# A change to a kernel

A Trainium2 kernel in Tile. Each change is traced through the code before it is run; then its result is given, and at the end why.

## The inputs

From the reference program:

~~~python
D_MODEL = 1024
BATCH = 1
SEQ = 512
DEPTH = 2
GRID_W = 64
CTX_LEN = 256
EPS = 1e-6
D_LRU = 384
LRU_BLOCKS = 6
LRU_BLOCK_DIM = D_LRU // LRU_BLOCKS
LRU_CONV = 4
LRU_C = 8.0
MLA_HEADS = 6
MLA_NOPE = 64
MLA_ROPE = 32
MLA_V = 64
MLA_Q_RANK = 384
MLA_KV_RANK = 256
MLA_SCALE = (MLA_NOPE + MLA_ROPE) ** -0.5
ROPE_PAIRS = MLA_ROPE // 4
ROPE_THETA = 10000.0
ATTN_BLOCK = 128
D_HY = 256
HY_CONV = 3
HY_ORDER = 2
HY_BANDS = 8
HY_EMB = 1 + 2 * HY_BANDS
HY_FFN = 64
D_MIX = D_LRU + MLA_HEADS * MLA_V + D_HY
D_IN = 2 * D_LRU + MLA_Q_RANK + MLA_KV_RANK + MLA_ROPE + 3 * D_HY
IN_SPLITS = [D_LRU, 2 * D_LRU, 2 * D_LRU + MLA_Q_RANK,
             2 * D_LRU + MLA_Q_RANK + MLA_KV_RANK,
             2 * D_LRU + MLA_Q_RANK + MLA_KV_RANK + MLA_ROPE]
PEER_HEADS = 8
PEER_NKEYS = 128
PEER_EXPERTS = PEER_NKEYS * PEER_NKEYS
PEER_DQ = 256
PEER_TOPK = 16
PEER_BLOCK = 128
kernel_name = "hybrid_rglru_mla_hyena_peer_prefix_dit"
F32 = jnp.float32
~~~

The reference program's inputs, by name, type and shape:

~~~text
x: float32 [1, 512, 1024]
c: float32 [1, 1024]
ctx: float32 [1, 256, 1024]
c_ctx: float32 [1024]
w_mod: float32 [2, 1024, 6144]
b_mod: float32 [2, 6144]
norm1_g: float32 [2, 1024]
norm2_g: float32 [2, 1024]
w_in: float32 [2, 1024, 2208]
w_out: float32 [2, 1024, 1024]
lru_conv_w: float32 [2, 4, 384]
lru_conv_b: float32 [2, 384]
lru_wr: float32 [2, 2, 6, 64, 64]
lru_br: float32 [2, 2, 384]
lru_wi: float32 [2, 2, 6, 64, 64]
lru_bi: float32 [2, 2, 384]
lru_lambda: float32 [2, 2, 384]
mla_q_norm_g: float32 [2, 384]
mla_wqb: float32 [2, 384, 576]
mla_kv_norm_g: float32 [2, 256]
mla_wkvb: float32 [2, 256, 768]
hy_conv_w: float32 [2, 3, 768]
hy_conv_b: float32 [2, 768]
hy_f_w1: float32 [2, 17, 64]
hy_f_b1: float32 [2, 64]
hy_f_w2: float32 [2, 64, 64]
hy_f_b2: float32 [2, 64]
hy_f_w3: float32 [2, 64, 1024]
hy_f_freq: float32 [2, 64]
hy_decay: float32 [2, 4, 256]
hy_skip: float32 [2, 2, 256]
peer_wq: float32 [2, 1024, 2048]
peer_keys: float32 [2, 2, 128, 128]
peer_u: float32 [2, 16384, 1024]
peer_v: float32 [2, 16384, 1024]
final_g: float32 [1024]
~~~

## The kernel

This version passes the check below. Parts that the changes do not touch are left out, as marked.

~~~python
import math
from contextlib import ExitStack, contextmanager, nullcontext
import numpy as np
import concourse.bass as bass
import concourse.tile as tile
from concourse import mybir
# ... lines 7 to 12 stand in the diff
ALU = mybir.AluOpType
AX = mybir.AxisListType
PSUM = bass.MemoryType.PSUM
DRAM = bass.MemoryType.DRAM
D = 1024
KD = 8
LX = 512
LC = 256
DEPTH = 2
EPS = 1e-6
HEADS = 6
NKEY = 128
# ... lines 25 to 37 left out
ALL, LO, HI = slice(0, 128), slice(0, 64), slice(64, 128)
COLS = {}
# ... lines 40 to 44 left out
NCOLS = _n
# ... lines 46 to 50 left out
    def w(self, name, shape=(128, 512)):
        return self.pool.tile(list(shape), F32, name=name, tag="w", bufs=self.nw)
    def S(self, name, shape=(128, 1024)):
        return self.pool.tile(list(shape), F32, name=name, tag="S", bufs=self.nS)
class Kern:
# ... lines 56 to 58 left out
    def pool(self, name, bufs=1, side="left", **kw):
        return self.tc.tile_pool(name=name, bufs=bufs, side=side, reuse_waits="tile", **kw)
    @contextmanager
    def prio(self, level):
        tc = self.tc
        old, outer = tc.cur_priority, self.level
        if level == outer:
            yield
            return
        tc.cur_priority, self.level = level * 100000 + self.at.get(level, 0), level
        yield
# ... lines 70 to 72 left out
    def banks(self, name, side="left", w=2, S=0):
        with self.tc.tile_pool(name="ps_" + name, bufs=1, space=PSUM, side=side, reuse_waits="tile") as pool:
            yield Banks(pool, w, S)
    def rstd(self, pool, ms, tag, rows=ALL):
        nc = self.nc
        m, y, t = (pool.tile([128, 1], F32, name=tag + n, bufs=2) for n in "myt")
        ms, mr, yr, tr = ms[rows], m[rows], y[rows], t[rows]
        nc.scalar.activation(yr, ms, AF.Sqrt, bias=self.epst[rows], scale=1.0 / D)
        nc.vector.tensor_scalar(mr, ms, -0.5 / D, -0.5 * EPS, op0=ALU.mult, op1=ALU.add)
        nc.vector.reciprocal(yr, yr)
        nc.vector.scalar_tensor_tensor(tr, yr, mr, yr, op0=ALU.mult, op1=ALU.mult)
        nc.vector.scalar_tensor_tensor(yr, tr, 1.5, yr, op0=ALU.add, op1=ALU.mult)
# ... lines 85 to 88 left out
    def mm(self, ps, ws, xs, start, stop):
        passes = ((0, 0),) if len(xs[0]) == 1 else ((1, 0), (0, 1), (0, 0))
        for n, (i, j) in enumerate(passes):
            for p, w, x in zip(ps, ws, xs):
                self.nc.tensor.matmul(p, w[i], x[j], start=start and n == 0, stop=stop and n == len(passes) - 1)
    def run(self):
        tc, nc, a = self.tc, self.nc, self.a
        with ExitStack() as es:
            pp = self.pp = es.enter_context(self.pool("persist"))
            dp = es.enter_context(tc.tile_pool(name="scratch", bufs=1, space=DRAM))
            self.ident = pp.tile([128, 128], F32, name="ident")
            nc.sync.dma_start(self.ident, a["ident"])
# ... lines 101 to 107 left out
            self.cols = pp.tile([128, DEPTH, NCOLS], F32, name="cols")
            nc.sync.dma_start(self.cols, a["cols"])
            self.scc = pp.tile([128, KD, 2], F32, name="scc")
            nc.sync.dma_start(self.scc, a["cc"])
            nc.scalar.activation(self.scc, self.scc, AF.Silu)
            self.iota = pp.tile([128, 128], F32, name="iota")
            nc.gpsimd.iota(self.iota, pattern=[[1, 128]], base=0, channel_multiplier=0,
                           allow_small_or_imprecise_dtypes=True)
            self.iotab = pp.tile([128, 128, 8], F16, name="iotab")
            for q in range(8):
                nc.vector.tensor_copy(self.iotab[:, :, q], self.iota)
            self.scaled = {}
            for v in (1, 128, -1, -2, -4, -16):
                self.scaled[v] = pp.tile([128, 128], F16, name=f"eye{v}")
                nc.scalar.mul(self.scaled[v], self.ident, float(v))
            self.starts = pp.tile([128, 16, 8], F16, name="starts")
            for r, (p0, _) in enumerate(PAIRS):
                nc.vector.memset(self.starts[:, r, :], float(p0))
            self.rows = dp.tile([DEPTH, 4, 2, D], F32, name="rows")
            self.spec = {}
            for l in range(DEPTH):
                for L in ((LX, LC) if l == 0 else (LX,)):
                    self.spec[l, L] = dp.tile([L // 128, 128, 2, 3, 256], F32, name=f"spec{l}_{L}")
            self.modcol = [pp.tile([128, 2, 2, 2, KD], F32, name=f"modcol{l}") for l in range(DEPTH)]
# ... lines 132 to 139 left out
    def schedule(self):
        a = self.a
        with ExitStack() as er:
            ec = ExitStack()
            self.context(ec, 0)
            with self.banks("ctx0", "right", w=2, S=1) as ps, ExitStack() as e0:
                md = e0.enter_context(self.pool("mod", side="right"))
                pm = e0.enter_context(self.banks("mod", "right", w=1))
                fl = e0.enter_context(self.pool("flt"))
                pf = e0.enter_context(self.banks("flt", "left", w=2, S=1))
                with self.prio(1), ExitStack() as e:
                    self.filters(fl, pf, 0, LC)
                    self.modulation(md, pm, 0, 0, 2)
                    st = self.front(e, ps, ps, 0, 1, 1, side="right")
# ... lines 154 to 158 left out
            self.gp = er.enter_context(self.pool("gath", side="right"))
            with self.prio(1), self.banks("rc", "right", w=2) as ps:
                gc = self.route(ps, 0, 1, "GG", side="right")
            with self.banks("x0", "left", w=2, S=2) as ps:
                with ExitStack() as e:
                    with self.prio(3):
                        pr = e.enter_context(self.banks("x0b", "right", w=2))
                        st = self.front(e, ps, pr, 0, 0, 3, split=False)
                        ex = ExitStack()
                        self.back(ps, pr, 0, 0, st, ex)
                ec.close()
            with self.prio(6):
                self.gtile_u(0, gc[0])
# ... lines 172 to 178 stand in the diff
                self.gtile_v(0, 1, 1, gc[1])
            with ExitStack() as ec, ExitStack() as e:
                self.context(ec, 1)
                ps = e.enter_context(self.banks("x1", "left", w=2, S=2))
                pr = e.enter_context(self.banks("x1b", "right", w=2))
                with self.prio(3):
                    st = self.front(e, ps, pr, 1, 0, 4, ctx=True)
# ... lines 186 to 192 stand in the diff
                    self.gtile_v(1, 0, i, gx[i])
    def col(self, l, name, i=0, p=128):
        o, _ = COLS[name]
        return self.cols[:p, l, o + i:o + i + 1]
    def dump(self, name, src):
        if self.dbg is not None and name in self.dbg:
            self.nc.sync.dma_start(self.dbg[name], src)
    def modulation(self, sp, ps, l, p0, p1):
        for _ in self.modparts(sp, ps, l, p0, p1, 4):
            pass
# ... lines 203 to 242 stand in the diff
        return t
    def load_split(self, pool, name, src, bufs=2, bufh=2, parts=1):
        n = KD // parts
        if parts > 2:
            raw = pool.tile([128, KD, 128], F32, name=name, bufs=bufs)
            self.nc.sync.dma_start(raw, src)
        out = []
        for q in range(parts):
            if parts > 2:
                part = raw[:, q * n:(q + 1) * n, :]
            else:
                part = pool.tile([128, n, 128], F32, name=name, bufs=bufs)
                self.nc.sync.dma_start(part, src[:, q * n:(q + 1) * n, :])
            hi = pool.tile([128, n, 128], F32R, name=name + "h", bufs=bufh)
            lo = pool.tile([128, n, 128], F32R, name=name + "l", bufs=bufh)
            self.split(hi, lo, part)
            out += [(hi[:, k, :], lo[:, k, :], part[:, k, :]) for k in range(n)]
        return out
    def sin_layer(self, pool, psrc, l, bname, L, out):
# ... lines 262 to 265 left out
        nc.vector.tensor_scalar(arg, psrc, self.col(l, bname, 0, 64), fr, op0=ALU.add, op1=ALU.mult)
        nc.vector.tensor_scalar(n, arg, 1.0 / TWO_PI, RND, op0=ALU.mult, op1=ALU.add)
        nc.vector.tensor_scalar(n, n, RND, None, op0=ALU.subtract)
        nc.vector.scalar_tensor_tensor(arg, n, -TP_HI, arg, op0=ALU.mult, op1=ALU.add)
        nc.vector.scalar_tensor_tensor(arg, n, -TP_LO, arg, op0=ALU.mult, op1=ALU.add)
        nc.vector.tensor_scalar(arg, arg, 3.1415925, -3.1415925, op0=ALU.min, op1=ALU.max)
        nc.scalar.activation(out, arg, AF.Sin)
    def filters(self, sp, ps, l, L):
        nc, a = self.nc, self.a
        nt = L // 128
# ... lines 276 to 288 left out
        p1 = ps.w("fp1")[:64, :L]
        nc.tensor.matmul(p1, w1, z, start=True, stop=True)
        h1 = sp.tile([64, L], F32, name="fh1")
        self.sin_layer(sp, p1, l, "hb1", L, h1)
# ... lines 293 to 296 left out
        for o in range(2):
            sl = slice(o * 512, (o + 1) * 512)
# ... lines 299 to 302 left out
            for t in range(nt):
                e = sp.tile([128, 512], F32, name="fe", bufs=2)
                nc.scalar.activation(e, dec, AF.Exp, scale=tn[:, t:t + 1])
# ... lines 306 to 312 left out
            nc.scalar.activation(rs, fsum, AF.Sqrt, bias=self.epst)
# ... lines 314 to 326 left out
            A, B = ([ab[:, x, 0, k, :] for k in range(nh)] for x in range(2))
            Ad, Bd = ([ab[:, x, 1, k, :] for k in range(nh)] for x in range(2))
            first = (self.ones[0:1, :], B[0][0:1])
            for m in range(nt):
# ... lines 331 to 335 left out
                self.chain(p[:, 0, :], [(fr[:, k, :], (A if m < nh else B)[k]) for k in range(nh)]
                           + [first] * (m < nh))
# ... lines 338 to 341 left out
                if m == 0:
                    pn = ps.w("fp1")[0:1, :256]
                    self.chain(pn, [(ny, A[k]) for k in range(nh)] + [(self.ones[0:1, 0:1], first[1])])
                    nc.vector.tensor_copy(st[0:1, 2, :], pn)
                nc.sync.dma_start(self.spec[l, L][m, :, o], st)
    def chain(self, p, pairs):
        for i, (w, x) in enumerate(pairs):
            self.nc.tensor.matmul(p, w, x, start=(i == 0), stop=(i == len(pairs) - 1))
    def normed(self, sp, src, name, bufs):
# ... lines 351 to 355 left out
        nc.vector.tensor_scalar(xn, src, r, None, op0=ALU.mult)
        return xn
    def transposed(self, sp, ps, l, n, s, tiles, hT, rest=None):
        nc = self.nc
        mc = self.modcol[l]
        for i, t in enumerate(tiles):
# ... lines 362 to 367 left out
            for k0 in range(0, KD, 4):
                p = ps.w("ptr")
                for k in range(4):
                    nc.tensor.transpose(p[:, k * 128:(k + 1) * 128], x[:, (k0 + k) * 128:(k0 + k + 1) * 128], self.ident)
                ks = slice(k0, k0 + 4)
                m = min(max(hT[0].shape[2] - i * 128, 0), 128)
                o = i * 128 + m - hT[0].shape[2]
                if len(hT) == 2 and m:
                    raw = sp.tile([128, 4, 128], F32, name="hraw", bufs=2)
                else:
                    raw = hT[0][:, ks, i * 128:i * 128 + 128] if m else rest[:, ks, o:o + 128]
                for k in range(4):
                    kk = k0 + k
                    sh, sc = mc[:, n, 0, s, kk:kk + 1], mc[:, n, 1, s, kk:kk + 1]
                    dst, src = raw[:, k, :], p[:, k * 128:(k + 1) * 128]
                    if k == 3:
                        nc.vector.tensor_scalar(dst, src, sc, sh, op0=ALU.mult, op1=ALU.add)
                    else:
                        nc.scalar.activation(dst, src, AF.Identity, bias=sh, scale=sc)
                if len(hT) == 2 and m:
                    self.split(*(h[:, ks, i * 128:i * 128 + m] for h in hT), raw[:, :, :m])
                    if m < 128:
                        nc.scalar.copy(rest[:, ks, o:o + 128 - m], raw[:, :, m:])
            yield x
    def front(self, es, ps, pr, l, s, low, side="left", split=True, ctx=False):
# ... lines 393 to 395 left out
        mp = es.enter_context(self.pool("mix" + tg, side=side))
        st = {"side": side}
        st["cat"] = mp.tile([128, KD, L], F32, name="cat")
# ... lines 399 to 402 left out
        lp = st["lin"].enter_context(self.pool("lin" + tg, side="right"))
# ... lines 404 to 406 left out
        if ctx:
            sc = {"side": side, "xx": [lp.tile([128, LC], F32, name=f"cxx_{i}") for i in range(3)],
# ... lines 409 to 411 left out
        with ExitStack() as es2:
            hp = es2.enter_context(self.pool("hyc" + tg, side=side))
            hc = [hp.tile([128, L], F32, name=f"hc_{i}") for i in range(6)]
            with self.pool("win" + tg, side=side) as sp:
# ... lines 416 to 438 left out
                def parts(name, L):
                    return [sp.tile([128, KD, L], F32R if split else F32, name=f"{name}{i}") for i in range(1 + split)]
                hT = parts("hT", L)
                for _ in self.transposed(sp, ps, l, 0, s, range(L // 128), hT):
                    pass
# ... lines 444 to 479 left out
    def back(self, ps, pr, l, s, st, ex, mods=()):
        nc, a = self.nc, self.a
        nt = (LC if s else LX) // 128
        if ex:
            self.res[0] = ex.enter_context(self.pool(f"xs{l}", side="right")).tile([128, nt, D], F32, name="xs")
        cat = st["cat"]
        with self.pool(f"wo{l}{s}", side="right") as sp, ExitStack() as es2:
# ... lines 487 to 495 left out
            first, later = ((0, 1, 2, 6, 7), (3, 4, 5)) if l else (range(KD), ())
# ... lines 497 to 503 left out
            for t in range(nt):
                x = cat[:, :, t * 128:(t + 1) * 128]
                parts = [x]
                if l:
                    parts = [tp.tile([128, KD, 128], F32R, name=f"wcat{n}", bufs=2) for n in "hl"]
# ... lines 509 to 514 left out
                tmp = tp.tile([128, D], F32, name="wotmp", bufs=2)
# ... lines 516 to 525 left out
    def hyena(self, ps, l, s, hc, cat, side):
        nc, a = self.nc, self.a
        L = LC if s else LX
        nt = L // 128
        nh, H = nt // 2, L // 2
        P = list(range(nh)) + list(range(nt + nh, 2 * nt))
        Q = list(range(nh, nt + nh))
        with self.pool(f"hy{l}{s}", side=side) as sp:
# ... lines 534 to 545 left out
            for o in range(2):
# ... lines 547 to 562 left out
                A, B = ([tok[:, i * nh + k, :] for k in range(nh)] for i in range(2))
# ... lines 564 to 581 left out
                for c in range(2):
# ... lines 583 to 588 left out
                    for dst, src in ((y[:, :H + 1], pP[:, c * 512:c * 512 + H + 1]),
                                     (back, pP[:, c * 512 + 1:c * 512 + H])):
                        nc.vector.scalar_tensor_tensor(dst, dst, skip, src, op0=ALU.mult, op1=ALU.add)
                    nc.vector.tensor_add(y[:, :H], y[:, :H], pQ[:, c, :])
                    nc.vector.tensor_sub(back, back, pQ[:, c, 1:])
                    nc.vector.tensor_mul(y if o == 0 else cat[:, 6 + c, :], y, hc[2 + 2 * o + c])
    def decay(self, sp, l):
        nc = self.nc
        lam = self.cols[:, l, COLS["lam"][0]:COLS["lam"][0] + 6]
        e, s, s2, q, m, p4, n4 = (sp.tile([128, 6], F32, name=f"sp{i}") for i in range(7))
        nc.vector.tensor_scalar(m, lam, -1.0, None, op0=ALU.mult)
        nc.vector.tensor_tensor(e, lam, m, op=ALU.min)
        nc.scalar.activation(e, e, AF.Exp)
        nc.vector.tensor_scalar(s, e, 2.0, None, op0=ALU.add)
# ... lines 603 to 605 left out
        nc.vector.tensor_scalar(q, s2, 2.0 / 17, 2.0 / 15, op0=ALU.mult, op1=ALU.add)
        for d in (13, 11, 9, 7, 5, 3, 1):
            nc.vector.tensor_mul(q, q, s2)
            nc.vector.tensor_scalar(q, q, 2.0 / d, None, op0=ALU.add)
        nc.vector.tensor_mul(q, q, s)
        nc.vector.scalar_tensor_tensor(q, m, 0.0, q, op0=ALU.max, op1=ALU.add)
        nc.vector.tensor_scalar(p4, q, 4.0, None, op0=ALU.mult)
        nc.vector.tensor_scalar(n4, q, -4.0, None, op0=ALU.mult)
        hb = sp.tile([128, 2, 6], F32, name="sphb")
        for i, n in enumerate(("lbr", "lbi")):
            o = COLS[n][0]
            nc.vector.tensor_scalar(hb[:, i], self.cols[:, l, o:o + 6], 0.5, None, op0=ALU.mult)
        return p4, n4, hb
    def lru(self, ps, l, s, st, full, mp):
        nc, a = self.nc, self.a
        L = LC if s else LX
        with self.pool(f"lru{l}{s}", side="right") as sp:
# ... lines 623 to 627 left out
            for d in range(2):
                g, T, A = {}, [], []
                for c in range(3):
                    for gi in range(2):
# ... lines 632 to 636 left out
                        nc.scalar.activation(t, p, AF.Tanh, bias=hb[:, gi, i:i + 1], scale=0.5)
                        g[gi, c] = t
                for c in range(3):
                    t = sp.tile([128, L], F32, name=f"lT{c}")
                    p, n = (v[:, d * 3 + c:d * 3 + c + 1] for v in (p4, n4))
                    nc.scalar.activation(t, g[0, c], AF.Tanh, bias=p, scale=p)
                    aa = sp.tile([128, L], F32, name=f"lA{c}")
                    nc.scalar.activation(aa, g[0, c], AF.Exp, bias=n, scale=n)
                    T.append(t)
                    A.append(aa)
                for c in range(3):
                    nc.scalar.activation(g[0, c], A[c], AF.Square)
                    nc.vector.scalar_tensor_tensor(T[c], g[0, c], 1.0, T[c], op0=ALU.add, op1=ALU.mult)
                    nc.vector.scalar_tensor_tensor(g[1, c], g[1, c], 1.0, xx[c], op0=ALU.add, op1=ALU.mult)
                for c in range(3):
                    nc.scalar.activation(T[c], T[c], AF.Sqrt, scale=0.25)
                for c in range(3):
                    nc.vector.tensor_mul(T[c], T[c], g[1, c])
                    h = st["cat"][:, c, :] if full and d == 0 else T[c]
                    init = 0.0 if s else self.ctxst[:, d, c:c + 1]
                    r = slice(None) if d == 0 else slice(None, None, -1)
                    nc.vector.tensor_tensor_scan(h[:, r], A[c][:, r], T[c][:, r], init, op0=ALU.mult, op1=ALU.add)
# ... lines 659 to 666 left out
    def rmsn(self, sp, ps, l, L, src, gname, n):
        nc = self.nc
        p = ps.w("bps")[:, :L]
        for i, t in enumerate(src):
# ... lines 671 to 674 left out
        nc.scalar.activation(rs, p, AF.Sqrt, bias=self.epst, scale=1.0 / n)
        nc.vector.reciprocal(rs, rs)
        for i, t in enumerate(src):
            nc.vector.scalar_tensor_tensor(t, t, self.col(l, gname, i), rs, op0=ALU.mult, op1=ALU.mult)
# ... lines 679 to 687 left out
    def mla(self, ps, pr, l, s, st, full, mods=iter(()), pool=None):
        nc, a = self.nc, self.a
        L = LC if s else LX
        nt = L // 128
        ckv, kr = st["ckv"], st["kr"]
        with nullcontext(pool) if pool else self.pool(f"mla{l}{s}", side=st["side"]) as sp:
# ... lines 694 to 740 left out
            def softmax(PT, h, qi, kT, qT):
# ... lines 742 to 749 left out
                nc.vector.tensor_scalar(mx, mx, -SCALE, None, op0=ALU.mult)
                P = sp.tile([128, nk * 128], F32, name="bP", bufs=3 - l)
                sm = sp.tile([128, 1], F32, name="bsm", bufs=3)
                nc.scalar.activation(P, S, AF.Exp, bias=mx, scale=SCALE, accum_out=sm)
                nc.vector.reciprocal(sm, sm)
                if dve:
                    nc.vector.tensor_scalar(P, P, sm, None, op0=ALU.mult)
                else:
                    nc.scalar.mul(P, P, sm)
                for k0, k1 in ((0, 2),) if s else ((0, 3), (3, 6)):
                    pt = pr.w("bpt")[:, :(k1 - k0) * 128]
                    for k in range(k0, k1):
                        nc.tensor.transpose(pt[:, (k - k0) * 128:(k - k0 + 1) * 128], P[:, k * 128:(k + 1) * 128],
                                            self.ident)
                    copy = nc.vector.tensor_copy if dve and k0 else nc.scalar.copy
                    copy(PT[:, k0:k1, :], pt.rearrange("p (k q) -> p k q", k=k1 - k0))
            def values(h0, qi, PT):
                po = ps.w("bpo")[:, :128]
                for k in range(nk):
                    for e in range(2):
                        c = slice((h0 + e) * 64, (h0 + e + 1) * 64)
# ... lines 771 to 779 left out
            for h0 in range(0, HEADS, 2):
                for qi in range(nt):
                    PT = sp.tile([128, 2, nk, 128], F32, name="bPT", bufs=2)
                    for e in range(2):
                        softmax(PT[:, e], h0 + e, qi, kT[h0 + e], qT[h0 + e])
                    if h0 + 2 < HEADS and qi >= nt - 2:
                        if qi == nt - 2:
                            kT += keys(h0 + 2)
                        qT.append(query(len(qT)))
                    if last:
                        values(*last)
                    last = h0, qi, PT
                    if qi % 2 == 1:
                        next(mods, None)
            values(*last)
    def route(self, ps, l, s, kinds, hT=None, iT=None, i2n=None, side="left", done=None):
        nc, a = self.nc, self.a
        gp = self.gp
        nt = len(kinds)
        N = nt * 128
        outs = {}
        with ExitStack() as es:
            if hT is None:
                hp = es.enter_context(self.pool(f"rh{l}{s}", side=side))
                hT = [hp.tile([128, KD, N], F32R, name=f"rhT{i}") for i in range(2)]
            T = hT[0].shape[2]
            rest = None
            if T < N:
                rest = es.enter_context(self.pool(f"rh{l}{s}", side="left")).tile([128, KD, N - T], F32, name="rhT")
            with self.pool(f"rn{l}{s}", side=side) as sp:
                A2 = self.load_row(sp, l, 2, s, "A2")
                B2 = self.load_row(sp, l, 1, s, "B2")
                for i, x in enumerate(self.transposed(sp, ps, l, 1, s, range(nt), hT, rest)):
                    if kinds[i] == "D":
                        continue
                    outs[i] = h = gp.tile([128, D], F32, name="ghx", bufs=2)
                    for dst, src in ((LO, HI), (HI, HI)) if kinds[i] == "H" else ((ALL, ALL),):
                        nc.vector.tensor_mul(h[dst], x[src], A2[src])
                        nc.vector.tensor_add(h[dst], h[dst], B2[dst])
            if done:
                done.close()
            sp = es.enter_context(self.pool(f"rt{l}{s}", side=side))
# ... lines 822 to 824 left out
            eid = {i: gp.tile([128, 128], I32, name="eid", bufs=3) for i in range(nt) if kinds[i] != "D"}
            for h in range(8):
                qT = []
                for j in range(2):
                    w = self.load_split(sp, "wpq", a["peer_wq"][l, 2 * h + j], 2, 2 + 2 * l, 4)
                    p = ps.w("ppq", (128, N))
                    for k in range(KD):
                        self.mm([p[:, :T]], [w[k]], [[t[:, k, :] for t in hT]], k == 0, k == KD - 1)
                    for k in range(KD if T < N else 0):
                        self.mm([p[:, T:]], [w[k][2:]], [[rest[:, k, :]]], k == 0, k == KD - 1)
                    qT.append(sp.tile([128, N], F32, name="qT", bufs=3))
                    nc.scalar.copy(qT[j], p)
                p = (ps.S if nt > 2 else ps.w)("psc", (128, 2 * nt, 128))
                for i in range(nt):
                    for j in range(2):
                        nc.tensor.matmul(p[:, 2 * i + j, :], qT[j][:, i * 128:(i + 1) * 128], kT[:, j, :],
                                         start=True, stop=True)
                for g in range(0, nt, 2):
                    self.top16(sp, [(p[:, 2 * i + j, :], sel[i][0][:, j, h, :], sel[i][1][:, j, h, :])
                                    for i in range(g, g + 2) for j in range(2)], 128)
                if h % 4 == 3:
                    for g in range(0, nt, 2):
                        self.select(sp, ps, sel[g:g + 2], h - 3)
                        for i in range(g, min(g + 2, nt)):
                            dst = (None, None) if kinds[i] == "G" else (iT[:, i], i2n[:, i])
                            self.experts(sp, ps, sel[i], h - 3, l, eid.get(i), *dst)
            for i in range(nt):
                gate = self.gates(sp, sel[i], kinds[i])
                if kinds[i] == "G":
                    self.dump(f"eid{l}{s}{i}", eid[i])
                    outs[i] = (outs[i], eid[i], gate, 128)
                    continue
                p = ps.w("prt", (128, 128))
                nc.tensor.transpose(p, gate, self.ident)
                g = sp.tile([128, 128], F32, name="rg")
                nc.scalar.mul(g, p, GSCALE)
                nc.scalar.copy(iT[:, i, 2], g)
                nc.vector.tensor_tensor(iT[:, i, 3], g, iT[:, i, 2], op=ALU.subtract)
                if kinds[i] == "H":
                    pair = []
                    for t, dt in ((eid[i], I32), (gate, F32)):
                        pair.append(gp.tile([128, 128], dt, name="eid" if dt == I32 else "gate", bufs=3))
                        nc.vector.tensor_copy(pair[-1][LO, LO], t[HI, LO])
                        nc.vector.tensor_copy(pair[-1][HI, LO], t[HI, HI])
                    outs[i] = (outs[i], *pair, 64)
        return outs
    def top16(self, sp, rows, n):
        v = self.nc.vector
        rep = sp.tile([128, len(rows), n], F32, name=f"rep{n}")
        for src, val, idx in rows:
            v.max(val[:, 0:8], src)
        for i, (src, val, idx) in enumerate(rows):
            v.match_replace(rep[:, i, :], val[:, 0:8], src, -3.0e38)
        for src, val, idx in rows:
            v.max_index(idx[:, 0:8], val[:, 0:8], src)
        for i, (src, val, idx) in enumerate(rows):
            v.max(val[:, 8:16], rep[:, i, :])
        for i, (src, val, idx) in enumerate(rows):
# ... lines 883 to 889 left out
    def select(self, sp, ps, sels, h0):
        nc = self.nc
        nt = len(sels)
        cand = sp.tile([128, nt, 4, NPAIR], F32, name="cand")
        for i, (v, iu, top, pos) in enumerate(sels):
            src = v[:, :, h0:h0 + 4, :]
            for a0, na in ((0, 1), (1, 1), (2, 1), (3, 1), (4, 1), (5, 3), (8, 8)):
                o, nb = PAIRS[a0]
                nc.vector.tensor_tensor(
                    cand[:, i, :, o:o + na * nb].rearrange("p h (a b) -> p h a b", a=na),
                    src[:, 0, :, a0:a0 + na].unsqueeze(3).to_broadcast([128, 4, na, nb]),
                    src[:, 1, :, 0:nb].unsqueeze(2).to_broadcast([128, 4, na, nb]), op=ALU.add)
        self.top16(sp, [(cand[:, i, h, :], sels[i][2][:, h0 + h, :], sels[i][3][:, h0 + h, :])
                        for i in range(nt) for h in range(4)], NPAIR)
    def experts(self, sp, ps, sel, h0, l, eid, iT, i2n):
        nc = self.nc
        v, iu, top, pos = sel
        hs = slice(h0, h0 + 4)
        pf = sp.tile([128, 8, 8], F16, name="pf", bufs=2)
        nc.scalar.copy(pf, pos[:, hs, :].rearrange("p h (u w) -> p (h u) w", w=8))
        f = sp.tile([128, 2, 4, 17], F16, name="kf", bufs=2)
        nc.vector.memset(f[:, 0, :, 0:1], 0.0)
        nc.scalar.copy(f[:, :, :, 1:17], iu[:, :, hs, :])
        d1 = sp.tile([128, 4, 16], F16, name="kd", bufs=2)
        nc.vector.tensor_tensor(d1, f[:, 0, :, 1:17], f[:, 0, :, 0:16], op=ALU.subtract)
        x1, x2 = (sp.tile([128, 16, 4, 16], F16, name="kx", bufs=2) for _ in range(2))
        for x, src in ((x1, d1), (x2, f[:, 1, :, 1:17])):
            nc.scalar.copy(x, src.rearrange("p h r -> p r h").unsqueeze(3).to_broadcast([128, 16, 4, 16]))
        bc = [128, 16, 8, 8]
        th = sp.tile(bc, F16, name="km", bufs=2)
        nc.vector.tensor_tensor(th, pf.unsqueeze(1).to_broadcast(bc), self.starts.unsqueeze(2).to_broadcast(bc),
# ... lines 921 to 925 left out
        for r in range(1, 16):
            for w in {3: (-4, 1), 5: (-4, -1), 8: (-4, -4)}.get(PAIRS[r - 1][1], (-PAIRS[r - 1][1],)):
                mm(p, self.scaled[w], flat[0][:, r, :], start=False, stop=(r == 15))
        bf = sp.tile([128, 8, 8], F16, name="kb", bufs=2)
        nc.scalar.copy(bf, p.rearrange("p (a b) -> p a b", b=8))
        nc.vector.tensor_tensor(flat[1], flat[1], flat[0], op=ALU.mult)
        eq = sp.tile(bc, F16, name="km", bufs=2)
        nc.vector.tensor_tensor(eq, bf.unsqueeze(1).to_broadcast(bc),
                                self.iotab[:, 0:16, :].unsqueeze(2).to_broadcast(bc), op=ALU.is_equal)
        nc.vector.tensor_tensor(flat[2], flat[2], eq.rearrange("p r a b -> p r (a b)"), op=ALU.mult)
        r0 = h0 * 16
        if eid is not None:
# ... lines 938 to 942 left out
            nc.vector.tensor_scalar(eid[:, r0:r0 + 64], p, float(l * NEXP), None, op0=ALU.add)
        if iT is not None:
# ... lines 945 to 948 left out
            nc.scalar.copy(iT[r0:r0 + 64, 0:2], p)
            nc.scalar.mul(i2n[r0:r0 + 64], p[:, 1], -1.0)
    def gates(self, sp, sel, kind):
        nc = self.nc
        top = sel[2]
        if kind == "G":
# ... lines 955 to 958 left out
        nc.vector.tensor_tensor(g3, top, top[:, :, 0:1].to_broadcast([128, 8, 16]), op=ALU.subtract)
        nc.scalar.activation(gate, gate, AF.Exp)
        sm = sp.tile([128, 8], F32, name="gsm", bufs=2)
        nc.vector.tensor_reduce(sm, g3, axis=AX.X, op=ALU.add)
        nc.vector.reciprocal(sm, sm)
        nc.vector.tensor_tensor(g3, g3, sm.unsqueeze(2).to_broadcast([128, 8, 16]), op=ALU.mult)
# ... lines 965 to 970 left out
    def gtile_u(self, l, routed):
# ... lines 972 to 975 left out
        for j in range(n):
            r = self.rows_of("peer_u", eid, j)
            nc.vector.scalar_tensor_tensor(junk, r, 1.0, hx, op0=ALU.mult, op1=ALU.mult, accum_out=dot[:, j:j + 1])
        nc.scalar.activation(dot[:, :n], dot[:, :n], AF.Gelu_apprx_tanh)
        nc.vector.tensor_mul(gate[:, :n], gate[:, :n], dot[:, :n])
    def gtile_v(self, l, s, t, routed):
# ... lines 982 to 984 left out
        for j in range(n):
            r = self.rows_of("peer_v", eid, j)
            if j == 0:
                nc.vector.tensor_scalar(acc, r, w[:, 0:1], None, op0=ALU.mult)
            else:
                nc.vector.scalar_tensor_tensor(acc, r, w[:, j:j + 1], acc, op0=ALU.mult, op1=ALU.add)
        row = dict(name="grow", bufs=5)
        g2 = self.load_row(self.gp, l, 3, s, **row)
        rows = ALL
        if n < 128:
            rows = HI
# ... lines 996 to 998 left out
        nc.vector.tensor_mul(acc[rows], acc[rows], g2[rows])
        res = self.gp.tile([128, D], F32, **row)
        nc.sync.dma_start(res[rows], self.sd[s][t][rows])
# ... lines 1002 to 1005 left out
        self.ended(self.gp, l, s, t, rows, acc, res, res, fg)
        if l == 0:
            nc.sync.dma_start(self.sd[s][t], res)
            if s == 0:
                nc.sync.dma_start(self.res[0][:, t, :], self.sd[0][t])
    def ended(self, sp, l, s, t, rows, y, old, res, fg=None):
        nc = self.nc
        nc.vector.tensor_add(res[rows], old[rows], y[rows])
        if self.dbg is not None:
            nc.sync.dma_start(self.dbg[f"xp{l}{s}{t}"][rows], res[rows])
        if l == 0:
            return
        ss = sp.tile([128, 1], F32, name="nss", bufs=2)
        nc.scalar.activation(y[rows], res[rows], AF.Square, accum_out=ss[rows])
# ... lines 1020 to 1034 stand in the diff
            iT = dn.tile([128, nt, 4, 128], F16, name="diT")
            i2n = dn.tile([128, nt, 128], F32, name="di2n")
            pu = es.enter_context(self.banks(f"du{l}", "left", w=2))
            P = [dn.tile([128, nA, T], F32, name="PA")]
            def slot(i):
                i %= nA + nB
                return P[0][:, i, :] if i < nA else P[1][:, i - nA, :]
            def runs(i0, i1):
                i = i0
                while i < i1:
                    k = i % (nA + nB)
                    t, k, e = (P[0], k, nA) if k < nA else (P[1], k - nA, nB)
                    n = min(e - k, i1 - i)
                    yield i - i0, n, t[:, k:k + n, :]
# ... lines 1049 to 1056 left out
            def ublock(i):
                u = [t.rearrange("p (k e) -> p k e", k=KD) for t in block("u", a["peer_ut"][l, i])[1]]
                p = pu.w("pst", (128, T))
                for k in range(KD):
                    self.mm([p], [[t[:, k, :] for t in u]], [[t[:, k, :] for t in hT]], k == 0, k == KD - 1)
                nc.scalar.activation(slot(i), p, AF.Gelu_apprx_tanh)
            def weights(c, t0, sp):
                w = cuts[c + 1] - cuts[c]
                t, c0 = divmod(t0, 128)
                p = pu.w("pwt", (128, 2 * NC, w))
                tk = slice(c0, c0 + 2 * NC)
                o1 = sp.tile([128, wid, 2 * NC], F16, name="o1")
                bc = [128, w, 2, NC]
                nc.vector.tensor_tensor(
                    o1[:, :w].rearrange("p i (b q) -> p i b q", b=2),
                    self.iotab[:, cuts[c]:cuts[c + 1]].unsqueeze(2).to_broadcast(bc),
                    iT[:, t, 0, tk].rearrange("p (b q) -> p b q", b=2).unsqueeze(1).to_broadcast(bc), op=ALU.is_equal)
                og = sp.tile([128, 2, wid, 2 * NC], F16, name="og", bufs=2)
                bc = [128, 2, w, 2 * NC]
# ... lines 1076 to 1091 stand in the diff
                                             start=(g == 0), stop=(g == 1))
                for o, n, rows in runs(cuts[c], cuts[c + 1]):
                    dst = rows[:, :, t0:t0 + 2 * NC]
                    nc.vector.scalar_tensor_tensor(dst, p[:, :, o:o + n].rearrange("p c i -> p i c"),
                                                   1.0 / GSCALE, dst, op0=ALU.mult, op1=ALU.mult)
            def vblock(i, sp):
                r0 = l * NEXP + i * 128
                if vn and i % vn == vn - 1:
                    raw = dn.tile([128, D], F32, name="uv", bufs=2 + l)
                    nc.sync.dma_start(raw, a["peer_v"][r0:r0 + 128, :])
                    v, w = [raw], [slot(i)]
                else:
                    raw, v = block("v", a["peer_v"][r0:r0 + 128, :])
                    w = [sp.tile([128, nd * 128], F32R, name=n, bufs=2) for n in ("wh", "wl")]
                    self.split(*w, slot(i)[:, :nd * 128])
                vh = [[x[:, h * 512:(h + 1) * 512] for x in v] for h in range(2)]
                for t in range(nd):
                    for h in range(2):
                        self.mm([acc[t][:, h * 512:(h + 1) * 512]], [[x[:, t * 128:(t + 1) * 128] for x in w]],
                                [vh[h]], i == 0, i == 127)
                if half:
                    for h in range(2):
                        nc.tensor.matmul(acc[nd][h * 64:(h + 1) * 64], slot(i)[:, nd * 128:T],
                                         raw[:, h * 512:(h + 1) * 512], start=(i == 0), stop=(i == 127))
            with self.banks(f"r{l}", "right", w=2, S=2) as ps:
                gx = self.route(ps, l, 0, "D" * nd + "H" * (nt - nd) + "G" * (4 - nt), hT, iT, i2n, "right", ex)
            for i in range(nA):
                ublock(i)
            ew = es.enter_context(ExitStack())
# ... lines 1121 to 1140 stand in the diff
                ex = ExitStack()
                self.res[0] = ex.enter_context(self.pool("xs1", side="right")).tile([128, 4, D], F32, name="xs")
            free = P[0].rearrange("p i t -> p (i t)")
            g2, fg, *rest = (free[:, i * D:(i + 1) * D] for i in range(2 + 2 * nt))
            nc.sync.dma_start(g2, bcast_rows(self.rows[l, 3, 0, :]))
            if l:
                nc.sync.dma_start(fg, bcast_rows(a["final_g"]))
            for t in range(nt):
                rows = ALL if t < nd else LO
                nc.sync.dma_start(rest[t][rows], self.sd[0][t][rows])
            for t in range(nt):
                res, y = rest[t], rest[nt + t]
                if t < nd:
# ... lines 1154 to 1158 left out
                self.ended(dn, l, 0, t, ALL if t < nd else LO, y, res, res if l else self.res[0][:, t, :], fg)
        return gx, ex
def dft_constants(L):
    nt = L // 128
    H = L // 2
    nh = nt // 2
    t = np.arange(H + 1, dtype=np.float64)[:, None]
    even = np.pi * t * np.arange(0, L, 2) / L
    odd = np.pi * t * np.arange(1, L, 2) / L
    sign = (-1.0) ** np.arange(H)
    def forward(m, first):
        m = m[:H].copy()
        m[0] = first
# ... lines 1172 to 1176 left out
    inv = np.concatenate([m.T.reshape(nh, 128, H + 1) for m in
                          (re, -np.sin(odd) / L, np.cos(odd) / L, -np.sin(even) / L)])
    alt = (-1.0) ** np.arange(H + 1)[None, :] / (2 * L)
# ... lines 1180 to 1183 left out
    order = np.concatenate([np.arange(H + 1), np.arange(L - 1, H, -1)])
    return {f"fwd{L}": fwd.transpose(1, 0, 2, 3).astype(np.float32), f"inv{L}": inv.transpose(1, 0, 2).astype(np.float32),
            f"alt{L}": alt.astype(np.float32), f"z{L}": z[order].T, f"tneg{L}": -tt[order].reshape(nt, 128).T}
def shape_constants():
    c = {"ident": np.eye(128, dtype=np.float32), "nyq": np.zeros((128, 128), np.float32)}
# ... lines 1189 to 1195 left out
    ang = np.concatenate([ar, ar, ac, ac], axis=1).T
# ... lines 1197 to 1205 left out
def layout(i):
# ... lines 1207 to 1210 left out
    d["cc"] = np.stack([i["c"].reshape(KD, 128), i["c_ctx"].reshape(KD, 128)], axis=-1).transpose(1, 0, 2)
    d["w_mod"] = i["w_mod"].reshape(DEPTH, KD, 128, 6, D).transpose(0, 3, 1, 2, 4)
    d["b_mod"] = np.stack([i["b_mod"]] * 2, axis=1)
    ng = np.stack([i["norm1_g"], i["norm2_g"]], axis=1)
    d["ng"] = np.stack([ng, ng], axis=1)
# ... lines 1216 to 1218 left out
    d["w_in"] = w.reshape(DEPTH, KD, 128, 18, 128).transpose(0, 3, 2, 1, 4)
    d["w_out"] = i["w_out"].reshape(DEPTH, KD, 128, D)
# ... lines 1221 to 1226 left out
    cols = np.zeros((128, DEPTH, NCOLS), np.float32)
    def put(name, arr):
        o, n = COLS[name]
        arr = arr.reshape(DEPTH, n, -1)
        cols[:arr.shape[2], :, o:o + n] = arr.transpose(2, 0, 1)
# ... lines 1232 to 1244 left out
    d["cols"] = cols
# ... lines 1246 to 1251 left out
    d["peer_wq"] = i["peer_wq"].reshape(DEPTH, KD, 128, 16, 128).transpose(0, 3, 2, 1, 4)
# ... lines 1253 to 1255 left out
    d["peer_ut"] = i["peer_u"].reshape(DEPTH, NKEY, 128, KD, 128).transpose(0, 1, 4, 3, 2).reshape(DEPTH, NKEY, 128, D)
# ... lines 1257 to 1260 left out
def kernel(**inputs):
# ... lines 1262 to 1265 left out
    args = {k: nc.dram_tensor(f"in_{k}_dram", v.shape, mybir.dt.from_np(v.dtype), kind="ExternalInput").ap()
            for k, v in arrays.items()}
    out = nc.dram_tensor("out_0_dram", (LX, D), F32, kind="ExternalOutput").ap()
# ... lines 1269 to 1272 left out
~~~

## The check

Each version is built for the chip and then run in the instruction-level simulator with its race detector on. The run must end, and the outputs must be finite and agree with the reference within bounds. A version can fail by a data race, a semaphore race, a deadlock, NaN or inf, wrong values, a read of memory that it has not written, or a refusal by the build. The simulator fills memory that was never written with NaN and refuses most reads of bytes that still belong to an earlier tile. Tile gives a tile its slot at its first write; tiles of one tag take their slots in the order in which the code first writes them, while other ready work may be reordered; a deadlock over slots is found when the kernel is built. The race detector takes semaphore waits and drains, with what follows from them, as order. Queue order serves between TensorE's matmuls and transposes, except in the row-tile case below; on another engine it does not order a compute instruction's write after an earlier compute instruction's read, whatever the distance. It also counts as data races, when nothing orders them, two engines on one PSUM bank and 32-partition quadrant, reads included; two matmuls from different row tiles of one tiling mode into one bank and quadrant; and two Pool instructions in which different Q7 cores both read or both write the same 16 partitions, the cores being counted from each operand's start partition. A wait on an engine's compute instruction covers its earlier compute instructions. Most reads of SBUF or PSUM bytes last written under another tensor's name are refused, padding included.

## Change 1, to the kernel above

~~~diff
--- before.py
+++ after.py
@@ -7,6 +7,7 @@
 F32 = mybir.dt.float32
 F32R = mybir.dt.float32r
 F16 = mybir.dt.float16
+F8 = mybir.dt.float8e4
 I32 = mybir.dt.int32
 U32 = mybir.dt.uint32
 AF = mybir.ActivationFunctionType
@@ -172,7 +173,7 @@
                 self.gtile_v(0, 1, 0, gc[0])
                 self.gtile_u(0, gc[1])
             with self.prio(3):
-                gx, ex = self.peer_x(0, 384, 6, (32,), ex)
+                gx, ex = self.peer_x(0, 384, 6, 32, 32, 0, ex)
             with self.prio(6):
                 self.gtile_u(0, gx[3])
                 self.gtile_v(0, 0, 3, gx[3])
@@ -186,7 +187,7 @@
                 with self.prio(4):
                     self.back(ps, pr, 1, 0, st, None, (2, 6))
             with self.prio(5):
-                gx, _ = self.peer_x(1, 320, 0, (32,), ex)
+                gx, _ = self.peer_x(1, 320, 0, 32, 40, 8, ex)
             with self.prio(6):
                 for i in sorted(gx, reverse=True):
                     self.gtile_u(1, gx[i])
@@ -203,40 +204,43 @@
     def modparts(self, sp, ps, l, p0, p1, bufs):
         nc, a = self.nc, self.a
         mc = self.modcol[l]
-        for part in range(p0, p1):
-            n, kind = divmod(part, 3)
-            p = ps.w("pmod", (128, 256))
-            b = sp.tile([128, 256], F32, name="bmod")
-            r = sp.tile([128, 256], F32, name="rmod")
-            if kind < 2:
-                nc.gpsimd.memset(r, 0.0)
-            gain = sp.tile([128, 256], F32, name="gmod") if kind == 1 else None
-            rows = [slice(32 * g, 32 * g + 2) for g in range(4)]
-            cols = [slice(256 * g, 256 * (g + 1)) for g in range(4)]
-            for k in range(KD):
-                w = sp.tile([128, D], F32, name="wmod", bufs=bufs)
-                nc.sync.dma_start(w, a["w_mod"][l, part, k])
+        rows = [slice(32 * g, 32 * g + 2) for g in range(4)]
+        cols = [slice(256 * g, 256 * (g + 1)) for g in range(4)]
+        pair = bufs // 2
+        for first in range(p0, p1, pair):
+            parts = [(i, part, *divmod(part, 3)) for i, part in enumerate(range(first, first + pair))]
+            p = ps.w("pmod", (128, pair, 256))
+            b = sp.tile([128, pair, 256], F32, name="bmod")
+            r = sp.tile([128, pair, 256], F32, name="rmod")
+            nc.gpsimd.memset(r, 0.0)
+            gain = sp.tile([128, 256], F32, name="gmod")
+            for g in range(4):
+                for i, part, n, kind in parts:
+                    nc.sync.dma_start(b[rows[g], i], a["b_mod"][l, :, part * D + g * 256:part * D + (g + 1) * 256])
+                    if kind == 1:
+                        nc.sync.dma_start(gain[rows[g]], a["ng"][l, :, n, cols[g]])
+            for i, part, n, kind in parts:
+                for k in range(KD):
+                    w = sp.tile([128, D], F32, name="wmod", bufs=bufs)
+                    nc.sync.dma_start(w, a["w_mod"][l, part, k])
+                    for g in range(4):
+                        nc.tensor.matmul(p[rows[g], i], self.scc[:, k, :], w[:, cols[g]],
+                                         start=(k == 0), stop=(k == KD - 1))
+                slot = {(0, 2): 0, (1, 0): 1, (1, 1): 2, (1, 2): 3}.get((n, kind))
                 for g in range(4):
-                    nc.tensor.matmul(p[rows[g]], self.scc[:, k, :], w[:, cols[g]],
-                                     start=(k == 0), stop=(k == KD - 1))
-            for g in range(4):
-                nc.sync.dma_start(b[rows[g]], a["b_mod"][l, :, part * D + g * 256:part * D + (g + 1) * 256])
-                if kind == 1:
-                    nc.sync.dma_start(gain[rows[g]], a["ng"][l, :, n, cols[g]])
-            slot = {(0, 2): 0, (1, 0): 1, (1, 1): 2, (1, 2): 3}.get((n, kind))
-            for g in range(4):
-                rg = r[rows[g]]
-                nc.vector.tensor_add(rg, p[rows[g]], b[rows[g]])
-                if kind == 1:
-                    nc.vector.scalar_tensor_tensor(rg, rg, 1.0, gain[rows[g]], op0=ALU.add, op1=ALU.mult)
-                if slot is not None:
-                    nc.sync.dma_start(self.rows[l, slot, :, cols[g]], rg)
-            if kind < 2:
-                pt = ps.w("ptmod", (128, 2, 4, 32))
-                for q in range(2):
-                    nc.tensor.transpose(pt[:, q].rearrange("p g s -> p (g s)"), r[:, q * 128:(q + 1) * 128], self.ident)
-                nc.vector.tensor_copy(mc[:, n, kind].rearrange("p s (g q) -> p q g s", q=2), pt[:, :, :, 0:2])
-            yield
+                    rg = r[rows[g], i]
+                    nc.vector.tensor_add(rg, p[rows[g], i], b[rows[g], i])
+                    if kind == 1:
+                        nc.vector.scalar_tensor_tensor(rg, rg, 1.0, gain[rows[g]], op0=ALU.add, op1=ALU.mult)
+                    if slot is not None:
+                        nc.sync.dma_start(self.rows[l, slot, :, cols[g]], rg)
+            for i, part, n, kind in parts:
+                if kind < 2:
+                    pt = ps.w("ptmod", (128, 2, 4, 32))
+                    for q in range(2):
+                        nc.tensor.transpose(pt[:, q].rearrange("p g s -> p (g s)"), r[:, i, q * 128:(q + 1) * 128], self.ident)
+                    nc.vector.tensor_copy(mc[:, n, kind].rearrange("p s (g q) -> p q g s", q=2), pt[:, :, :, 0:2])
+                yield
     def load_row(self, pool, l, slot, s, name, **kw):
         t = pool.tile([128, D], F32, name=name, **kw)
         self.nc.sync.dma_start(t, bcast_rows(self.rows[l, slot, s, :]))
@@ -1020,15 +1024,13 @@
         r = self.rstd(sp, ss, "nr", rows)
         nc.vector.scalar_tensor_tensor(res[rows], res[rows], r[rows], fg[rows], op0=ALU.mult, op1=ALU.mult)
         nc.sync.dma_start(self.out[t * 128:(t + 1) * 128, :][rows], res[rows])
-    def peer_x(self, l, T, vn, ring, ex):
+    def peer_x(self, l, T, vn, nA, nB, nkeep, ex):
         nc, a = self.nc, self.a
         nd, half = divmod(T, 128)
         nt = nd + bool(half)
         NC = 8
         nch, wid = 4, 32
         cuts = [wid * i for i in range(nch + 1)]
-        nA = ring[0]
-        nB = 64 - nA
         with ExitStack() as es:
             dn = es.enter_context(self.pool(f"dn{l}"))
             hT = [dn.tile([128, KD, T], F32R, name=f"dhT{i}") for i in range(2)]
@@ -1076,16 +1078,21 @@
                 nc.vector.tensor_tensor(og[:, :, :w], o1[:, :w].unsqueeze(1).to_broadcast(bc),
                                         iT[:, t, 2:4, tk].unsqueeze(2).to_broadcast(bc), op=ALU.mult)
                 for b in range(2):
-                    cb = c0 + b * NC
-                    o2 = sp.tile([128, 128, NC], F16, name="o2", bufs=2)
-                    if b:
-                        for q in range(NC):
-                            nc.scalar.activation(o2[:, :, q], self.iota, AF.Abs, bias=i2n[:, t, cb + q:cb + q + 1])
-                        nc.scalar.activation(o2, o2, AF.Relu, bias=1.0, scale=-1.0)
+                    cb, i = c0 + b * NC, t0 // NC + b
+                    if i < nkeep and c:
+                        o2 = keep[:, i]
                     else:
-                        nc.vector.tensor_tensor(
-                            o2, self.iotab, iT[:, t, 1, cb:cb + NC].unsqueeze(1).to_broadcast([128, 128, NC]),
-                            op=ALU.is_equal)
+                        tmp = o2 = sp.tile([128, 128, NC], F16, name="o2", bufs=2)
+                        if i < nkeep:
+                            o2 = keep[:, i]
+                        if b == 0:
+                            nc.vector.tensor_tensor(
+                                o2, self.iotab, iT[:, t, 1, cb:cb + NC].unsqueeze(1).to_broadcast([128, 128, NC]),
+                                op=ALU.is_equal, saturate=False)
+                        else:
+                            for q in range(NC):
+                                nc.scalar.activation(tmp[:, :, q], self.iota, AF.Abs, bias=i2n[:, t, cb + q:cb + q + 1])
+                            nc.scalar.activation(o2, tmp, AF.Relu, bias=1.0, scale=-1.0, saturate=False)
                     for q in range(NC):
                         for g in range(2):
                             nc.tensor.matmul(p[:, b * NC + q, :], o2[:, :, q], og[:, g, :w, b * NC + q],
@@ -1121,20 +1128,22 @@
             sp = ew.enter_context(self.pool(f"dw{l}"))
             if nB:
                 P.append(sp.tile([128, nB, T], F32, name="PB"))
+            if nkeep:
+                keep = sp.tile([128, nkeep, 128, NC], F8, name="keep")
             pa = es.enter_context(self.banks(f"da{l}", "left", w=nt - nd, S=nd))
             acc = [pa.S(f"dacc{i}") if i < nd else pa.w(f"dacc{i}") for i in range(nt)]
-            for c in range(-1, nch):
-                u = range(max(nA, cuts[c + 2]), cuts[c + 3]) if c + 2 < nch else ()
-                w = range(0, T, 2 * NC) if c + 1 < nch else ()
-                v = range(cuts[c], cuts[c + 1]) if c >= 0 else ()
-                n = max(len(u), len(v))
-                for k in range(n):
-                    for c0 in w[k * len(w) // n:(k + 1) * len(w) // n]:
+            late = max(0, 2 * wid - nA - nB)
+            for m in range(-wid, 128):
+                c, k = divmod(m, wid)
+                if c + 1 < nch:
+                    w = range(0, T, 2 * NC)
+                    k, n = (k, wid) if c < 0 else (k - late, wid - late)
+                    for c0 in w[max(k, 0) * len(w) // n:max(k + 1, 0) * len(w) // n]:
                         weights(c + 1, c0, sp)
-                    if k < len(v):
-                        vblock(v[k], sp)
-                    if k < len(u):
-                        ublock(u[k])
+                if m >= 0:
+                    vblock(m, sp)
+                if nA <= m + nA + nB < 128:
+                    ublock(m + nA + nB)
             ew.close()
             ex = None
             if l == 0:
~~~

### Trace

1. The diff, hunk by hunk.
 - `F8 = mybir.dt.float8e4` adds a dtype name.
 - The two `peer_x` calls now pass `nA, nB, nkeep`: 32, 32, 0 for layer 0 (T=384) and 32, 40, 8 for layer 1 (T=320).
 - `modparts` handles `pair = bufs // 2` parts per PSUM tile `pmod` of (128, pair, 256); tiles `b` and `r` gain a pair axis, and `gain` is allocated once per pair.
 - The signature of `peer_x` changes, and `nB = 64 - nA` goes.
 - `weights` can place `o2` in `keep[:, i]` (F8) and reuse it for chunks c > 0, with `saturate=False` on two writes.
 - The end of `peer_x` allocates `keep` and replaces the chunk loop by one loop over m that issues `weights`, `vblock(m)` and `ublock(m + nA + nB)`.

2. `modparts`, shape and bank. `modulation` passes bufs=4, so pair=2, and `p` is 2*256*4 = 2048 bytes, one bank. Does the second part's `start=(k == 0)` destroy the first? For part index 0, the k=7 matmuls for all four g precede index 1's k=0 in program order. The Trainium skill (PSUM) says that a first matmul clears the bits and not the data, over the bank and the written quadrants. Group 0 issues no further accumulation, so its data stands at columns 0..255 while group 1 writes 256..511. This closes.

3. `modparts`, engines on one bank. VectorE reads `p[rows[g], 0]` while TensorE goes on to `p[rows[g], 1]` in the same bank and quadrants. Both accesses are to one tensor, and Tile orders same-bank accesses of two engines within a tensor. Row tiles do not differ either: every matmul has K=128, and only the column tile changes with g. This closes as well.

4. `modparts`, slot cycle. With `banks("mod", "right", w=1)`, does `ptmod` wait on a `pmod` that waits on it? All `tensor_add` reads of `p` stand in the second loop, before the third loop's first `ps.w("ptmod"...)` write. `pmod` can be released before `ptmod` is first written, and index 0's `ptmod` is read by `tensor_copy` before index 1's. No cycle.

5. `modparts`, data. `nc.gpsimd.memset(r, 0.0)` fills all 128 partitions of both parts, and the eight 2-row groups are added on top, so `r[:, i, q*128:(q+1)*128]` is written whole before its transpose. For pair (0,1), `gain` is loaded for kind 1 only; pairs (2,3) and (4,5) hold at most one kind 1 each, so one `gain` tile suffices. In (2,3) nothing writes or reads `gain`, so it takes no slot. The bufs value of the interleaved callers is left out, so their pair is not known.

6. `weights`, kept values. For t0=0 the indices are `i` = 0, 1; for t0=48 they are 6, 7; for t0=64 they are 8, 9, beyond nkeep=8. Chunk c=0 writes `keep[:, 0..7]`, and c=1..3 take `o2 = keep[:, i]`. The contents compare `iota` with `iT[:, t, 1]` or `i2n`, neither of which depends on c. The values are 0 and 1, exact in F8. Chunk 0's calls finish in program order at m=-1 and chunk 1's begin at m=0, so the kept bytes have a writer under the same name. At layer 0, `i < 0` is false and the unbound `keep` is never touched.

7. `weights`, operands. `o2` in F8 is the stationary operand beside an F16 `og`. The Trainium skill (TensorE) treats fp8 without a perf mode as an ordinary one-element-per-cell operand; it does not say whether fp8 and fp16 may be mixed. Nor does it say what `saturate=False` does. VectorE and ScalarE write `keep` in SBUF, where the PSUM 4-byte write rule does not apply. Some risk of a refusal stays open, with no line showing one.

8. Space. At layer 1, `PB` grows from 32 to 40 slots: 8*320*4 = 10240 bytes. `keep` is 8*128*8 = 8192 bytes. Growth is 18432 bytes per partition. `block` (the `uv` tiles) stands in left-out lines, so the total cannot be formed.

9. The new loop at layer 0: nA+nB=64, late=0. The prologue `for i in range(nA): ublock(i)` makes blocks 0..31. At m=-32, c=-1 and k=0, and `ublock(m + nA + nB)` is `ublock(32)`. At m=-1 it is `ublock(63)`. `weights(1, ...)` starts at m=0 with `cuts[1]..cuts[2]` = 32..64, all made. At m=0, `vblock(0)` reads slot 0, then `ublock(64)` overwrites slot 0, since 64 % 64 = 0. At m=63, `ublock(127)` is the last. Every block 0..127 is made once.

10. The new loop at layer 1: nA+nB=72, late = max(0, 64-72) = 0. The prologue again makes 0..31. The first trip is still m=-32, from `range(-wid, 128)`. The condition `nA <= m + nA + nB < 128` reads 32 <= 40 < 128, so the first block issued is `ublock(40)`. Trip m=-31 gives 41, m=-1 gives 71, m=0 gives 72, and m=55 gives 127. Which trip issues 32..39? It would take m=-40..-33, and the loop has no such trips. The prologue stops at 31, and `ublock` has no other printed call. Blocks 32..39 are never made.

11. Who writes those slots before the first read? `slot(32)` has 32 % 72 = 32, which is not below nA, so it is `P[1][:, 0, :]`; blocks 32..39 are `PB[:, 0:8, :]`. The next block to land there is 104 (104 % 72 = 32), issued at m=32. The first read comes at m=0: c=0, k=0, n=32, `len(w)` = 320/16 = 20, so the slice is `w[0:0]` and empty. At m=1 the slice is `w[0:1]`, giving `weights(1, 0)`. There `runs(32, 64)` starts with k=32, taking t=P[1], k=0, e=40, n = min(40, 32) = 32, and yields `PB[:, 0:32, :]`. The `scalar_tensor_tensor` has `dst` as its in1: it multiplies into `PB[:, 0:32, 0:16]`. PB slots 8..31 hold blocks 40..63, but slots 0..7 have no writer before that read.

12. Could those bytes be defined by accident? `PB` is a fresh `sp.tile([128, nB, T], F32, name="PB")` of pool `dw1`, with no memset. Its bytes are either never written, hence NaN fill, or last written under another tensor's name, which the check refuses. Both are a read of memory that the tile has not written. Tile's dependency tracking supplies no missing write.

13. The rest of the layer 1 ring. For chunk 64..96, `runs` splits at k=71: 8 slots of PB, then 24 of PA. `ublock(m+72)` takes slot m%72 after `vblock(m)` has read it. `weights(2, ...)` at m=32..63 needs blocks up to 95, issued by m=23. These are consistent; the fault is confined to 32..39.

14. Weighing. The fault in steps 10-11 lies on every schedule, since no instruction writes `PB[:, 0:8]` before `weights(1, 0)` reads it. The F8 operand rules and the space total are only possible refusals, and a build refusal would come first if one exists. The bank sharing in `modparts` closed. The forecast is a read of unwritten (or another tile's) bytes in layer 1's `peer_x`, at the first `weights(1, ...)`.

Verdict before the run: it reads memory that it has not written, or goes out of bounds (chance of passing: 4 in 100).

### Result

The version read memory that it had not written, or went out of bounds.

~~~text
RuntimeError: Attempt to read data for sbuf tensor PB_31086 (id: 4389) accessed memory that's potentially conflicting with
  - wmod_27147 (line 224, 
~~~

## Trying a fix

Steps 10 and 11 found this fault: the message's `PB_31086` is layer 1's `PB`, whose slots 0..7 have no writer before the first read. The bytes read there still carry `wmod_27147`, the name on the message's line 224, where the text is cut. A repair must issue blocks 32..39.

~~~diff
--- before.py
+++ after.py
@@ -1134,7 +1134,7 @@
             acc = [pa.S(f"dacc{i}") if i < nd else pa.w(f"dacc{i}") for i in range(nt)]
             late = max(0, 2 * wid - nA - nB)
-            for m in range(-wid, 128):
+            for m in range(-max(wid, nB), 128):
                 c, k = divmod(m, wid)
-                if c + 1 < nch:
+                if 0 <= c + 1 < nch:
                     w = range(0, T, 2 * NC)
                     k, n = (k, wid) if c < 0 else (k - late, wid - late)
~~~

Layer 1 starts at m=-40, so `ublock` covers 32..127 once each; layer 0 still starts at -32. For m=-40..-33, c is -2, and the new lower bound keeps `weights(-1, ...)` out. `PB[:, 0:8]` is written before `weights(1, 0)` reads it. No tile grows. The remaining risk is a second fault hidden so far, in the F8 `keep` values or the ring, which counts out consistently: block m+72 follows `vblock(m)`. Chance of passing: 88 in 100.

The patched version passed the check.

The run confirms that blocks 32..39 were the missing writer; the patched version was not run on a chip. The patch cures it, keeps nB=40 and nkeep=8 and gives nothing up. The lower bound on `c + 1` was not tested alone. The same blocks could instead be issued just after `P.append`. The try's "the message's line 224" is false: 224 is a line of the failing program, the one that allocates `wmod`.

## Why change 1 failed

The rule that decides the case is the check's own: most reads of SBUF or PSUM bytes last written under another tensor's name are refused. That the in-place multiply in `weights(1, 0)` is the refused reader is likely, since the instruction is not printed.

The starting kernel was protected by `u = range(max(nA, cuts[c + 2]), cuts[c + 3])`, which at c=-1 gave 32..63.

A chip would be harmed: by the code, the activations of eight blocks are never computed, stale bytes are scaled instead and then used by `vblock(32)` to `vblock(39)`. That is not run.

The trace in hindsight. Steps 10 and 11 decided it. Step 6 is false in "chunk 1's begin at m=0": with 20 entries the m=0 slice is `w[0:0]`, so they begin at m=1, as step 11 counts. Step 9 is false in "`weights(1, ...)` starts at m=0": with 24 entries, 24 // 32 = 0, so it starts at m=1 there too. Step 11's "The first read comes at m=0" is the same slip; its own next sentences put the read at m=1. Steps 7 and 8 rested on left-out lines or unknown builder behaviour. The patched version still uses the F8 `keep` beside the F16 `og`, with `saturate=False`, and keeps both sizes; it passed the build and the check. Chip behaviour there is not run.

To carry over. When a ring buffer is enlarged and a producer runs a fixed distance ahead in one merged loop, compute the first index the loop produces and compare it with the last one the prologue made; here 40 against 31 left a gap of eight blocks.
